# Holding the last output-projection pieces back from the attention loop and issuing them, at lowered priority, behind the final attention PV product at the start of the MLP

A Trainium2 kernel in Tile, reviewed for correctness before it was run.

## The reference

~~~python
import jax, jax.numpy as jnp
from jax import lax
import numpy as np
D_MODEL = 1024
BATCH = 1
SEQ = 1024
DEPTH = 1
HEAD_DIM = 64
ROT_DIM = HEAD_DIM // 4
ROPE_THETA = 500000.0
EPS = 1e-6
NEG = -1e30
A_HEADS = 8
A_PATTERNS = ((128, 1), (512, 4), (2048, 16))
A_BLOCK = 128
B_HEADS = 8
B_KV_HEADS = 2
B_GROUP = B_HEADS // B_KV_HEADS
CMP_LEN = 32
CMP_STRIDE = 16
CMP_HIDDEN = 256
SEL_BLOCK = 64
SEL_TOPK = 8
WIN = 512
NSA_Q_BLOCK = 64
N_BRANCH = 3
A_WIDTH = A_HEADS * HEAD_DIM
B_WIDTH = B_HEADS * HEAD_DIM
KV_WIDTH = B_KV_HEADS * HEAD_DIM
MIX_WIDTH = A_WIDTH + B_WIDTH
IN_SIZES = (A_WIDTH, A_WIDTH, A_WIDTH, B_WIDTH, KV_WIDTH, KV_WIDTH, KV_WIDTH, KV_WIDTH, KV_WIDTH, KV_WIDTH, B_HEADS * N_BRANCH)
IN_WIDTH = 3 * A_WIDTH + B_WIDTH + 6 * KV_WIDTH + B_HEADS * N_BRANCH
D_FF = 4 * D_MODEL
kernel_name = 'hybrid_dilated_nsa_block'
def rms_norm(x, g):
    xf = x.astype(jnp.float32)
    y = xf * lax.rsqrt(jnp.mean(xf * xf, axis=-1, keepdims=True) + EPS)
    return (y * g.astype(jnp.float32)).astype(x.dtype)
def rope_cos_sin(pos):
    inv = ROPE_THETA ** (-jnp.arange(0, ROT_DIM, 2, dtype=jnp.float32) / ROT_DIM)
    ang = pos.astype(jnp.float32)[:, None] * inv[None, :]
    return jnp.cos(ang), jnp.sin(ang)
def apply_rope(x, cos, sin):
    half = ROT_DIM // 2
    xr = x[..., :ROT_DIM].astype(jnp.float32)
    x1, x2 = xr[..., :half], xr[..., half:]
    rot = jnp.concatenate([x1 * cos - x2 * sin, x2 * cos + x1 * sin], axis=-1)
    return jnp.concatenate([rot.astype(x.dtype), x[..., ROT_DIM:]], axis=-1)
def split_columns(proj):
    out, start = [], 0
    for n in IN_SIZES:
        out.append(proj[..., start:start + n])
        start += n
    return out
def to_heads(a, n):
    B, T, _ = a.shape
    return a.reshape(B, T, n, HEAD_DIM).transpose(0, 2, 1, 3)
def masked_softmax(s, mask):
    s = jnp.where(mask, s, NEG)
    m = jnp.max(s, axis=-1, keepdims=True)
    e = jnp.where(mask, jnp.exp(s - m), 0.0)
    den = jnp.sum(e, axis=-1, keepdims=True)
    return e / jnp.maximum(den, 1e-30)
def to_strided(a, dilation, sub_pad):
    B, H, T, hd = a.shape
    a = jnp.pad(a, ((0, 0), (0, 0), (0, sub_pad * dilation - T), (0, 0)))
    return a.reshape(B, H, sub_pad, dilation, hd).transpose(0, 1, 3, 2, 4)
def from_strided(a, T):
    B, H, d, S = a.shape[:4]
    a = jnp.moveaxis(a, 2, 3)
    return a.reshape((B, H, S * d) + a.shape[4:])[:, :, :T]
def dilated_window_attn(q, k, v, window, dilation):
    B, H, T, hd = q.shape
    n_back = window // dilation
    blk = A_BLOCK
    sub = -(-T // dilation)
    nb = -(-sub // blk)
    sub_pad = nb * blk
    qs = to_strided(q, dilation, sub_pad).reshape(B, H, dilation, nb, blk, hd)
    def band(a):
        ab = to_strided(a, dilation, sub_pad).reshape(B, H, dilation, nb, blk, hd)
        prev = jnp.pad(ab[:, :, :, :-1], ((0, 0), (0, 0), (0, 0), (1, 0), (0, 0), (0, 0)))
        return jnp.concatenate([prev, ab], axis=4)
    kb, vb = band(k), band(v)
    s = jnp.einsum('bhrnqd,bhrnkd->bhrnqk', qs, kb, preferred_element_type=jnp.float32) * (hd ** -0.5)
    qi = jnp.arange(blk)[:, None] + blk
    ki = jnp.arange(2 * blk)[None, :]
    dist = qi - ki
    mask = (dist >= 0) & (dist <= n_back) & ((ki >= blk) | (jnp.arange(nb)[:, None, None] > 0))
    s = jnp.where(mask, s, NEG)
    m = jnp.max(s, axis=-1)
    e = jnp.where(mask, jnp.exp(s - m[..., None]), 0.0)
    den = jnp.sum(e, axis=-1)
    o = jnp.einsum('bhrnqk,bhrnkd->bhrnqd', e, vb.astype(jnp.float32)) / den[..., None]
    o = from_strided(o.reshape(B, H, dilation, sub_pad, hd), T)
    m = from_strided(m.reshape(B, H, dilation, sub_pad), T)
    den = from_strided(den.reshape(B, H, dilation, sub_pad), T)
    return o, m, den
def dilated_mixture(q, k, v):
    res = [dilated_window_attn(q, k, v, w, d) for (w, d) in A_PATTERNS]
    m_all = res[0][1]
    for r in res[1:]:
        m_all = jnp.maximum(m_all, r[1])
    num, wsum = 0.0, 0.0
    for o, m, den in res:
        w = den * jnp.exp(m - m_all)
        num = num + w[..., None] * o
        wsum = wsum + w
    return (num / wsum[..., None]).astype(q.dtype)
def compress_tokens(a, pe, w1, w2):
    B, G, T, hd = a.shape
    nc = (T - CMP_LEN) // CMP_STRIDE + 1
    idx = jnp.arange(nc)[:, None] * CMP_STRIDE + jnp.arange(CMP_LEN)[None, :]
    blocks = a[:, :, idx] + pe
    hid = jax.nn.gelu(blocks.reshape(B, G, nc, CMP_LEN * hd) @ w1)
    return hid @ w2
def cmp_sel_overlap(nc, ns):
    c0 = jnp.arange(nc) * CMP_STRIDE
    s0 = jnp.arange(ns) * SEL_BLOCK
    ov = jnp.minimum(c0[:, None] + CMP_LEN, s0[None, :] + SEL_BLOCK) - jnp.maximum(c0[:, None], s0[None, :])
    return jnp.clip(ov, 0, None).astype(jnp.float32) / CMP_LEN
def nsa_attention(q, k_cmp, v_cmp, cmp_end, k_sel, v_sel, k_win, v_win, gates):
    B, G, R, T, hd = q.shape
    scale = hd ** -0.5
    ns = T // SEL_BLOCK
    n_sel = min(SEL_TOPK, ns)
    nqb = T // NSA_Q_BLOCK
    overlap = cmp_sel_overlap(k_cmp.shape[2], ns)
    k_sel_b = k_sel.reshape(B, G, ns, SEL_BLOCK, hd)
    v_sel_b = v_sel.reshape(B, G, ns, SEL_BLOCK, hd)
    pad = ((0, 0), (0, 0), (WIN, 0), (0, 0))
    k_win_p = jnp.pad(k_win, pad)
    v_win_p = jnp.pad(v_win, pad)
    gather_blocks = jax.vmap(jax.vmap(lambda blocks, ids: blocks[ids]))
    sblk = jnp.arange(ns)
    f32 = jnp.float32
    def one_block(b):
        t0 = b * NSA_Q_BLOCK
        qb = lax.dynamic_slice_in_dim(q, t0, NSA_Q_BLOCK, axis=3)
        gb = lax.dynamic_slice_in_dim(gates, t0, NSA_Q_BLOCK, axis=3)
        tpos = t0 + jnp.arange(NSA_Q_BLOCK)
        sc = jnp.einsum('bgrqd,bgcd->bgrqc', qb, k_cmp, preferred_element_type=f32) * scale
        p_cmp = masked_softmax(sc, cmp_end[None, :] <= tpos[:, None])
        o_cmp = jnp.einsum('bgrqc,bgcd->bgrqd', p_cmp, v_cmp.astype(f32))
        imp = jnp.einsum('bgrqc,cs->bgqs', p_cmp, overlap)
        cur = (tpos // SEL_BLOCK)[:, None]
        forced = (sblk == 0) | (sblk == cur) | (sblk == cur - 1)
        score = jnp.where(forced, imp + 2.0, jnp.where(sblk > cur, -1.0, imp))
        _, idx = lax.top_k(score, n_sel)
        kg = gather_blocks(k_sel_b, idx).reshape(B, G, NSA_Q_BLOCK, n_sel * SEL_BLOCK, hd)
        vg = gather_blocks(v_sel_b, idx).reshape(B, G, NSA_Q_BLOCK, n_sel * SEL_BLOCK, hd)
        kpos = (idx[..., None] * SEL_BLOCK + jnp.arange(SEL_BLOCK)).reshape(B, G, NSA_Q_BLOCK, n_sel * SEL_BLOCK)
        ss = jnp.einsum('bgrqd,bgqkd->bgrqk', qb, kg, preferred_element_type=f32) * scale
        p_sel = masked_softmax(ss, (kpos <= tpos[:, None])[:, :, None])
        o_sel = jnp.einsum('bgrqk,bgqkd->bgrqd', p_sel, vg.astype(f32))
        kw = lax.dynamic_slice_in_dim(k_win_p, t0, WIN + NSA_Q_BLOCK, axis=2)
        vw = lax.dynamic_slice_in_dim(v_win_p, t0, WIN + NSA_Q_BLOCK, axis=2)
        kpos_w = t0 - WIN + jnp.arange(WIN + NSA_Q_BLOCK)
        dist = tpos[:, None] - kpos_w[None, :]
        wmask = (dist >= 0) & (dist < WIN) & (kpos_w[None, :] >= 0)
        sw = jnp.einsum('bgrqd,bgkd->bgrqk', qb, kw, preferred_element_type=f32) * scale
        p_win = masked_softmax(sw, wmask)
        o_win = jnp.einsum('bgrqk,bgkd->bgrqd', p_win, vw.astype(f32))
        out = gb[..., 0:1] * o_cmp + gb[..., 1:2] * o_sel + gb[..., 2:3] * o_win
        return out.astype(q.dtype)
    outs = lax.map(one_block, jnp.arange(nqb))
    return outs.transpose(1, 0, 4, 2, 3, 5).reshape(B, T, G * R * hd)
def setup_inputs(seed: int = 0) -> dict:
    key = jax.random.key(seed)
    ks = jax.random.split(key, 16)
    f32 = jnp.float32
    L = DEPTH
    hd = HEAD_DIM
    def nrm(k, shape, fan_in):
        return jax.random.normal(k, shape, f32) * fan_in ** -0.5
    def gain(k, shape):
        return 1.0 + 0.02 * jax.random.normal(k, shape, f32)
    return {
        'x': jax.random.normal(ks[0], (BATCH, SEQ, D_MODEL), f32),
        'norm_mix': gain(ks[1], (L, D_MODEL)),
        'w_in': nrm(ks[2], (L, D_MODEL, IN_WIDTH), D_MODEL),
        'cmp_pe_k': 0.1 * jax.random.normal(ks[3], (L, CMP_LEN, hd), f32),
        'cmp_w1_k': nrm(ks[4], (L, CMP_LEN * hd, CMP_HIDDEN), CMP_LEN * hd),
        'cmp_w2_k': nrm(ks[5], (L, CMP_HIDDEN, hd), CMP_HIDDEN),
        'cmp_pe_v': 0.1 * jax.random.normal(ks[6], (L, CMP_LEN, hd), f32),
        'cmp_w1_v': nrm(ks[7], (L, CMP_LEN * hd, CMP_HIDDEN), CMP_LEN * hd),
        'cmp_w2_v': nrm(ks[8], (L, CMP_HIDDEN, hd), CMP_HIDDEN),
        'g_out_a': gain(ks[9], (L, A_WIDTH)),
        'g_out_b': gain(ks[10], (L, B_WIDTH)),
        'w_out': nrm(ks[11], (L, MIX_WIDTH, D_MODEL), MIX_WIDTH),
        'norm_mlp': gain(ks[12], (L, D_MODEL)),
        'w_up': nrm(ks[13], (L, D_MODEL, D_FF), D_MODEL),
        'w_down': nrm(ks[14], (L, D_FF, D_MODEL), D_FF),
        'norm_final': gain(ks[15], (D_MODEL,)),
    }
def reference(x, norm_mix, w_in, cmp_pe_k, cmp_w1_k, cmp_w2_k, cmp_pe_v, cmp_w1_v, cmp_w2_v, g_out_a, g_out_b, w_out, norm_mlp, w_up, w_down, norm_final):
    B, T, _ = x.shape
    cos, sin = rope_cos_sin(jnp.arange(T))
    nc = (T - CMP_LEN) // CMP_STRIDE + 1
    cmp_end = jnp.arange(nc) * CMP_STRIDE + CMP_LEN - 1
    cos_c, sin_c = rope_cos_sin(cmp_end)
    h_res = x
    for l in range(DEPTH):
        h = rms_norm(h_res, norm_mix[l])
        qa, ka, va, qb, kc, vc, ksl, vsl, kwn, vwn, gl = split_columns(h @ w_in[l])
        qa = apply_rope(to_heads(qa, A_HEADS), cos, sin)
        ka = apply_rope(to_heads(ka, A_HEADS), cos, sin)
        oa = dilated_mixture(qa, ka, to_heads(va, A_HEADS))
        oa = oa.transpose(0, 2, 1, 3).reshape(B, T, A_WIDTH)
        qn = apply_rope(to_heads(qb, B_HEADS), cos, sin).reshape(B, B_KV_HEADS, B_GROUP, T, HEAD_DIM)
        k_cmp = apply_rope(compress_tokens(to_heads(kc, B_KV_HEADS), cmp_pe_k[l], cmp_w1_k[l], cmp_w2_k[l]), cos_c, sin_c)
        v_cmp = compress_tokens(to_heads(vc, B_KV_HEADS), cmp_pe_v[l], cmp_w1_v[l], cmp_w2_v[l])
        k_sel = apply_rope(to_heads(ksl, B_KV_HEADS), cos, sin)
        v_sel = to_heads(vsl, B_KV_HEADS)
        k_win = apply_rope(to_heads(kwn, B_KV_HEADS), cos, sin)
        v_win = to_heads(vwn, B_KV_HEADS)
        gates = jax.nn.sigmoid(gl).reshape(B, T, B_KV_HEADS, B_GROUP, N_BRANCH).transpose(0, 2, 3, 1, 4)
        ob = nsa_attention(qn, k_cmp, v_cmp, cmp_end, k_sel, v_sel, k_win, v_win, gates)
        mixed = jnp.concatenate([rms_norm(oa, g_out_a[l]), rms_norm(ob, g_out_b[l])], axis=-1)
        h_res = h_res + mixed @ w_out[l]
        h = rms_norm(h_res, norm_mlp[l])
        h_res = h_res + jnp.square(jax.nn.relu(h @ w_up[l])) @ w_down[l]
    return rms_norm(h_res, norm_final)
_drawn_inputs = setup_inputs
def setup_inputs(seed=0):
    import zlib
    import numpy as np
    out = dict(_drawn_inputs(seed))
    spreads = {}
    factors = {'cmp_pe_k': 3.361,
     'g_out_a': 18.964,
     'g_out_b': 17.976,
     'norm_mlp': 10.334,
     'norm_final': 8.19}
    for name, (base, spread) in spreads.items():
        noise = np.random.default_rng([zlib.crc32(name.encode()), seed]).standard_normal(out[name].shape)
        drawn = base * np.exp(spread * noise) if base else spread * noise
        out[name] = __import__('jax').numpy.asarray(drawn.astype(out[name].dtype))
    for name, factor in factors.items():
        out[name] = (out[name] * factor).astype(out[name].dtype)
    return out
~~~

## The kernel before

This version passed the check below.

Parts that the change does not touch are left out, as marked.

~~~python
import math
from contextlib import ExitStack, contextmanager
import numpy as np
import concourse.bass as bass
import concourse.tile as tile
from concourse import mybir
F32 = mybir.dt.float32
F32R = mybir.dt.float32r
BF = mybir.dt.bfloat16
FH = mybir.dt.float16
AF = mybir.ActivationFunctionType
OP = mybir.AluOpType
AX = mybir.AxisListType
PSUM = bass.MemoryType.PSUM
T = 1024
D = 1024
NT = 8
KD = 8
HD = 64
DFF = 4096
NEG = -1e30
EPS = 1e-6
PSCALE = 4096.0
P1 = "a0 kv0 qk1 c0 a1 c1 qk2 v1 a2 qk3 kw0 qb0 qb1 a3 X G kb1 Q7 W7 C7 ks0"
CUT = 0
ISS = 0
ORD = [5, 7, 6, 4, 3, 2, 1, 0]
STG = (1, 5, 7, 8, 9)
LATE = 1000
WAITN, WAITA = (3, 4)
WR = 2
WC = 512
X0 = 256
FB = "qr qb ot cs cm oc".split()
RATE = [0.2, 0.5, 0.6, 1.0, 0.3, 0.5, 0.1, 0.6]
DEPA, DEPB = (1, 4)
LOA = "DPP"
HIA = "A"
LOB = "DPP"
HIB = "A"
QS = "AAAA"
CM = 1
WHI = "A"
KS = "AA"
PAA, PAB = (4, 4)
EV = "AAAA"
CH = [("qk", 0), ("v", 0), ("kv", 0), ("qk", 1), ("qk", 2), ("v", 1), ("qk", 3), ("qb", 0), ("qb", 1), ("ks", 0),
      ("kw", 0)]
def build(tc, A, out):
    nc = tc.nc
    es = ExitStack()
    opened = []
    pe, act, dve, pool, sp = nc.tensor, nc.scalar, nc.vector, nc.gpsimd, nc.sync
    @contextmanager
    def later(n):
        tc.cur_priority += n
        yield
# ... lines 58 to 60 left out
    def mkpool(name, bufs=1, side="left", space=None):
        kw = dict(name=name, bufs=bufs, side=side, reuse_waits="tile")
        if space is not None:
            kw["space"] = space
            kw.pop("side")
        cm = tc.tile_pool(**kw)
        p = cm.__enter__()
# ... lines 68 to 85 left out
    def const(name, shape, p=cst):
        t = p.tile(shape, F32, name="c_" + name)
        sp.dma_start(t, A[name])
        return t
    gvec = cst.tile([128, 3, 8], F32, name="gvec")
    gmix, gout, gmlp = gvec[:, 0], gvec[:, 1], gvec[:, 2]
    expo = cst.tile([128, NT], F32, name="expo")
# ... lines 93 to 104 left out
    hh = htp.tile([128, KD, T], F32R, name="hh")
    hl = htp.tile([128, KD, T], F32R, name="hl")
    gate = cs2.tile([128, NT, 24], F32, name="gate")
    ST, V = {}, {}
    OFF = {c: 256 * i for i, c in enumerate(CH)}
    WB = {}
    xtra = {}
    atp = [None]
    def alt(tag, shape, dt, n, per=3):
        p, cnt = xtra.get(tag, (None, 0))
        if p is not None and n:
            xtra[tag] = (p, cnt + 1)
            if cnt % per == per - 1:
                return p.tile(shape, dt, name=tag + "x", bufs=n)
        return (wk if tag == "ns" else atp[0]).tile(shape, dt, name=tag, bufs=dict(ns=3, hl=3, pt=3)[tag])
    def big(name="ns", hl=False):
        if hl:
            return atp[0].tile([128, T], F32, name=name, tag="hl", bufs=3)
        return wk.tile([128, T], F32, name=name, tag="ns", bufs=3)
    VG = {("qk", 0): (0, 256, 256), ("v", 1): (1, 0, 256), ("ks", 0): (2, 128, 128), ("kw", 0): (3, 128, 128)}
    ones = wp.tile([128, 128], F32, name="ones")
    pool.memset(ones, 1.0)
    wsq = wp.tile([128, 4, KD], F32, name="wsq")
    vsc = cs2.tile([128, 4], F32, name="vsc")
    r1v = wp.tile([128, 4, NT], F32, name="r1v")
# ... lines 130 to 145 left out
    def load_w(c, j, w, k, hi=None, lo=None):
        if hi is None:
            hi = wp.tile([128, k, w], F32R, name="wh", bufs=5)
            lo = wp.tile([128, k, w], F32R, name="wl", bufs=5)
        for n, a in enumerate(range(0, w, 256 if k > 1 else w)):
            b = min(w, a + 256) if k > 1 else w
            r = wp.tile([128, k, b - a], F32, name="wr%d" % n, bufs=1 if n else WR)
            sp.dma_start(r, A["w_in"][j * k * 128:(j + 1) * k * 128, OFF[c] + a:OFF[c] + b].rearrange("(k p) c -> p k c", p=128))
            split(hi[:, :, a:b], lo[:, :, a:b], r, eng=WHI[j % len(WHI)] if k > 1 else "A")
            if n == 0:
                t = r
        v_squares(c, j, t)
        return hi, lo
    def rope(x, nh, cos, sin):
        xv = x.rearrange("p (h d) -> p h d", d=HD)
        t1 = wp.tile([128, 4, 16], F32, name="ro1", bufs=2)
        t2 = wp.tile([128, 4, 16], F32, name="ro2", bufs=1)
# ... lines 163 to 171 left out
    ss = cs2.tile([128, NT], F32, name="ss")
    rms = cst.tile([128, 2, NT], F32, name="rms")
# ... lines 174 to 179 left out
    def v_tile():
        v = vp.tile([128, NT, 2, 130], FH, name="v", bufs=3)
        pool.memset(v[:, :, :, 128:129], 1.0)
        return v
    def alloc_out(c):
# ... lines 185 to 187 left out
        if kind in ("qk", "kv") or kind in ("ks", "kw") and c not in ST:
            ST[c] = stp.tile([128, NT, 256], F32, name="st")
# ... lines 190 to 194 left out
    def evac(c, t, ps):
        kind = c[0]
        if t == 0 and kind != "qb":
            alloc_out(c)
        cos, sin = rope_cos[:, t], rope_sin[:, t]
        if kind == "qb":
            s = wp.tile([128, 256], F32, name="vt", bufs=2)
# ... lines 202 to 209 left out
        elif kind == "v":
            v = wp.tile([128, 256], F32, name="vt", bufs=2)
# ... lines 212 to 214 left out
        else:
# ... lines 216 to 218 left out
            v = wp.tile([128, 256], F32, name="vt", bufs=2)
# ... lines 220 to 225 left out
    w0h = w0p.tile([128, KD, 512], F32R, name="w0h")
    w0l = w0p.tile([128, KD, 512], F32R, name="w0l")
    acc = w0p.tile([128, T], F32, name="acc")
    ps0 = [pp.tile([128, 512], F32, name="ps") for _ in range(NT)]
    def load_x(k, cuts):
        t = big()
        for j, s in enumerate(cuts):
            sp.dma_start(t[:, s], A["xT"][k * 128:(k + 1) * 128, s])
            if k == 0 and j == 0:
                load_w(CH[0], 0, 512, 1, w0h[:, 0:1], w0l[:, 0:1])
        for s in cuts:
# ... lines 237 to 242 left out
    def mix(t, k):
        ts = slice(t * 128, (t + 1) * 128)
        pe.matmul(ps0[t], hh[:, k, ts], w0h[:, k], start=k == 0, stop=False)
        pe.matmul(ps0[t], hh[:, k, ts], w0l[:, k], start=False, stop=False)
        pe.matmul(ps0[t], hl[:, k, ts], w0h[:, k], start=False, stop=k == KD - 1)
    sp.dma_start(gvec, A["gvec"])
    for k in range(KD):
# ... lines 250 to 281 left out
    def project(c):
        w = 280 if c[0] == "kw" else 256
        ws = [load_w(c, j, w, 2) for j in range(4)]
        for n, t in enumerate(ORD if c[0] == "qb" else range(NT)):
            ts = slice(t * 128, (t + 1) * 128)
            ps = bank("F", [128, 512], 2)[:, :w]
            for k in range(KD):
                hi, lo = ws[k // 2][0][:, k % 2], ws[k // 2][1][:, k % 2]
                pe.matmul(ps, hh[:, k, ts], hi, start=k == 0, stop=False)
                pe.matmul(ps, hh[:, k, ts], lo, start=False, stop=False)
                pe.matmul(ps, hl[:, k, ts], hi, start=False, stop=k == KD - 1)
            if n == 0 and c in VG:
                v_scale(c, bank("F", [128, 512]))
            evac(c, t, ps)
    BS, BT = 3, 2
    nbank = [dict(S=BS, T=BT, F=2, O=8 - BS - BT - 2), dict(S=BS, T=BT, F=1, O=8 - BS - BT - 1)]
    pst = dict(second=0)
    pst["pool"], ps1_close = mkpool("ps1", space=PSUM)
    def bank(tag, shape, bufs=None):
        if tag == "F" and nbank[pst["second"]]["F"] == 0:
            tag = "O"
        n = nbank[pst["second"]][tag]
        p = pst["pool"] if tag in "OF" else psp
        t = p.tile([128, 512], F32, name=tag, tag=tag, bufs=n)
        if len(shape) == 3:
            return t[:, :shape[1] * shape[2]].rearrange("p (a b) -> p a b", a=shape[1])
        return t[:, :shape[1]]
# ... lines 309 to 313 left out
    def k_stacks(ke, ko, srcs):
        n = len(srcs)
        ps = transposes(srcs)
        for e, o, i in zip(KS, (ke[0:64], ko[64:128]), (0, 64)):
# ... lines 318 to 323 left out
    def q_stacks(qe, qo, q2, srcs):
        n = len(srcs)
        ps = transposes(srcs)
        for e, o, i in zip(QS, (qe[0:64], qo[64:128], qe[64:128], qo[0:64]), (0, 64, 0, 64)):
# ... lines 328 to 333 left out
    def q2_tile(p, name):
        t = p.tile([128, 2, 4, 128], F32R, name=name, bufs=1)
# ... lines 336 to 345 left out
    def st_scores(u):
        n = u["n"]
        if paired(u) and u["e"]:
            nsf = first[0]["nsf"]
            u["hl"] = first[0]["hl"]
        else:
            nsf = u["nsf"] = alt("ns", [128, T], F32, 1)
            HI, LO = (HIB, LOB) if "i" in u else (HIA, LOA)
            u["hl"] = HI[cnt[0] % len(HI)], LO[cnt[0] % len(LO)]
            cnt[0] += 1
        ns = nsf[:, n * 128:] if paired(u) and u["e"] else nsf
        mn = wk.tile([128, 2], F32, name="mn", bufs=4)
        cuts = chunks(n)
        for j, (a, b) in enumerate(cuts):
            ps = bank("S", [128, 512], 3)
            w = (b - a) * 128
            cs = slice(a * 128, b * 128)
            pe.matmul(ps[:, :w], u["q"], u["k"][:, cs], start=True, stop=False)
            diag = "sc" in u and b == n
            u["lastQ"] = pe.matmul(ps[:, :w], u["q2"], u["k"][:, cs], start=False, stop=not diag)
            if diag:
                u["lastQ"] = pe.matmul(ps[:, w - 128:w], identb, tri, start=False, stop=True)
            o, x = ns[:, cs], ps[:, :w]
            if "sc" in u:
                o, x = (y.rearrange("p (b k) -> p b k", k=64) for y in (o, x))
                tab = u["sc"][:, 2 * a:2 * b, None].to_broadcast([128, 2 * (b - a), 64])
            else:
                tab = u["tab"][:, cs]
            u["ttr"] = dve.tensor_tensor_reduce(o, x, tab, -1.0, 3.0e38 if j == 0 else mn[:, 0:1],
                                                op0=OP.add, op1=OP.min, accum_out=mn[:, j:j + 1])
        j = len(cuts) - 1
        if u["hl"][1] == "P":
            (pool if 1 else dve).tensor_scalar(mn[:, j:j + 1], mn[:, j:j + 1], math.log(PSCALE), None, op0=OP.add)
        u["exp"] = act.activation(ns[:, :n * 128], ns[:, :n * 128], AF.Exp, scale=-1.0, bias=mn[:, j:j + 1])
    def st_trans(us):
        u = us[0]
        n = u["n"] * len(us)
        w = n * 128
        hl = alt("hl", [128, 2 * T], FH, 2)
        pt = alt("pt", [128, 16, 128], FH, 1, 4)
        p = u["nsf"][:, :w]
        hi, lo = hl[:, :w], hl[:, w:2 * w]
        sc = 1.0 if u["hl"][1] == "P" else PSCALE
        if u["hl"][0] == "D":
            dve.tensor_scalar(hi, p, sc, None, op0=OP.mult)
        else:
            act.activation(hi, p, AF.Copy, scale=sc)
        if u["hl"][1] == "P":
            pool.tensor_sub(lo, p, hi)
        else:
            dve.scalar_tensor_tensor(lo, p, PSCALE, hi, op0=OP.mult, op1=OP.subtract)
        sp.dma_start_transpose(pt[:, :2 * n], hl[:, :2 * w])
        for k, x in enumerate(us):
            m = k * x["n"]
            x["pt"] = [(pt[:, m + t], pt[:, n + m + t]) for t in range(x["n"])]
    def st_pv(u):
        n = u["n"]
        e = u["e"]
        if e == 0:
            OP2[0] = bank("O", [128, 130]).rearrange("p (a b) -> p a b", a=2)
        pss = OP2[0]
        ps = pss[:, e]
        for t in range(n):
            v = u["v"](t)
            ph, pl = u["pt"][t]
            pe.matmul(ps, ph, v[:, 64:129], start=t == 0, stop=False)
            pe.matmul(ps[:, 0:64], ph, v[:, 0:64], start=False, stop=False)
            pe.matmul(ps, pl, v[:, 64:129], start=False, stop=t == n - 1)
        if e == 0:
            return
        if "ev" in u:
            if EV[u["h"] // 2] == "A":
                act.activation(u["ev"], pss, AF.Copy)
            else:
                dve.tensor_copy(u["ev"], pss)
        else:
            dve.tensor_copy(u["out"], pss[:, :, 0:64])
            dve.tensor_copy(u["den"], pss[:, :, 64:65])
    OP2 = [None]
    pend = []
    def retire(n):
        while len(pend) > n:
            for u in pend.pop(0):
                st_pv(u)
                if "done" in u:
                    u["done"]()
    waiting = []
    def flush():
        while waiting:
            waiting.pop(0)[1]()
    def pinned(u, f):
        with ExitStack() as st:
            for x in ("exp", "ttr", "lastQ")[:ISS]:
                st.enter_context(tc.issue_after(u[x].ins))
            f()
    def attend(u):
        st_scores(u)
        if paired(u) and not u["e"]:
            first[0] = u
        else:
            us = [first[0], u] if paired(u) else [u]
            st_trans(us)
            pend.append(us)
            retire(DEPB if "i" in u else DEPA)
        for job in waiting:
            job[0] -= 1
        due = [job for job in waiting if job[0] <= 0]
        waiting[:] = [job for job in waiting if job[0] > 0]
        for job in due:
            with later(0):
                pinned(u, job[1])
        if "i" in u:
            pump(u)
    ropec = const("ropec", [128, 2, 16], wp)
    ov = const("ov", [128, 16], cs2)
    pec = const("pec", [128, 2, 2, 16], wp)
    kcs = cs2.tile([128, 2, 64], F32R, name="kcs")
    vc = cs2.tile([128, 2, 162], F32, name="vc")
# ... lines 464 to 469 left out
    def compress(kind):
        w2 = wp.tile([128, 2, 64], F32, name="w2", bufs=1)
# ... lines 472 to 476 left out
        c2 = stp.tile([128, 16, 2, 64], F32, name="st")
# ... lines 478 to 529 left out
    def a_pair(hp):
        c = ("qk", hp)
        st = ST[c]
        k = asp.tile([128, 2, NT, 128], F32R, name="ak", bufs=1)
        for a in (0, 4):
            k_stacks(k[:, 0, a:a + 4], k[:, 1, a:a + 4], [st[:, t, 128:256] for t in range(a, a + 4)])
        for a in (4, 0):
            oaw = asp.tile([128, 4, 2, 64], F32, name="oaw", bufs=1)
            den = asp.tile([128, 4, 2], F32, name="dena", bufs=2)
            q = asp.tile([128, 2, 4, 128], F32R, name="aq", bufs=2)
            q2 = aq2
            q_stacks(q[:, 0], q[:, 1], q2, [st[:, t, 0:128] for t in range(a, a + 4)])
            def done(den=den, oaw=oaw, a=a):
                dve.tensor_scalar(den, den, vsc[:, hp // 2:hp // 2 + 1], None, op0=OP.mult)
# ... lines 544 to 547 left out
            for i in range(3, -1, -1):
                for e in range(2):
                    u = dict(q=q[:, e, i], q2=q2[:, e, i], k=k[:, e].rearrange("p a b -> p (a b)"),
                             n=a + i + 1, tab=la[:, (7 - a - i) * 128:],
                             v=lambda t, e=e: V["a", hp][:, t, e], den=den[:, i, :, None], out=oaw[:, i], e=e)
                    if i == 0 and e == 1:
                        u["done"] = done
                    attend(u)
    asp, asp_close = mkpool("asp", side="right")
    la = asp.tile([128, T], F32, name="la")
# ... lines 558 to 564 left out
    ssq = cst.tile([128, NT, 2], F32, name="ssq")
    r2 = cst.tile([128, NT], F32, name="r2")
    gm32 = cst.tile([128, 8], F32, name="gm32")
    dve.tensor_scalar(gm32, gmlp, 32.0, None, op0=OP.mult)
    ssm = cst.tile([128, 2, NT], F32, name="ssm")
    rmm = cst.tile([128, 2, NT], F32, name="rmm")
# ... lines 571 to 575 left out
    def load_wo(ks):
        cuts = [(k, slice(c * 512, (c + 1) * 512)) for k in ks for c in range(2)]
        def step(n):
            if n >= len(cuts):
                return
            k, cs = cuts[n]
            raw = bpp.tile([128, 512], F32, name="wor", bufs=2)
            sp.dma_start(raw, A["w_out"][k * 128:(k + 1) * 128, cs])
            def f():
                if cs.start == 0:
                    wo[k] = tuple(wop.tile([128, T], F32R, name=x, bufs=4) for x in ("woh", "wol"))
# ... lines 587 to 595 left out
    def out_load(i):
        OA[i] = bpp.tile([128, 512], F32, name="oat", bufs=2)
        sp.dma_start(OA[i], oad[i])
        sp.dma_start(hr(i), A["x"][i * 128:(i + 1) * 128, :])
    def out_proj(i, half):
        st = {}
        def prep():
            mh = st["h"] = wop.tile([128, 4, 128], F32R, name="mh", bufs=2)
            ml = st["l"] = wop.tile([128, 4, 128], F32R, name="ml", bufs=2)
            if half == 0:
                s = OA.pop(i)
                act.activation(mh.rearrange("p a b -> p (a b)"), s, AF.Square, accum_out=ssm[:, 0, i:i + 1])
                rms_of(rmm[:, 0, i:i + 1], ssm[:, 0, i:i + 1], 512)
# ... lines 609 to 611 left out
            else:
                s = OB.pop(i).rearrange("p h d -> p (h d)")
            ps = transposes([s[:, j * 128:(j + 1) * 128] for j in range(4)])
            act.activation(mh, ps, AF.Copy)
            dve.tensor_sub(ml, ps, f32(mh))
        def part(c):
            cs = slice(c * WC, c * WC + WC)
            mh, ml = st["h"], st["l"]
            ps = bank("F", [128, 512], 2)[:, :WC]
            for k in range(4):
                wh, wl = wo[half * 4 + k]
                pe.matmul(ps, mh[:, k], wh[:, cs], start=k == 0, stop=False)
                pe.matmul(ps, mh[:, k], wl[:, cs], start=False, stop=False)
                pe.matmul(ps, ml[:, k], wh[:, cs], start=False, stop=k == 3)
            o = hr(i)[:, cs]
            dve.scalar_tensor_tensor(o, ps, rmm[:, half, i:i + 1], o, op0=OP.mult, op1=OP.add)
            if half == 0:
                return
            if c == 0:
                st["q"] = wop.tile([128, T], BF, name="mhq", tag="mh", bufs=2)
            act.activation(st["q"][:, cs], o, AF.Square, accum_out=ssq[:, i, c:c + 1])
            if c == 1:
                r = r2[:, i:i + 1]
# ... lines 635 to 639 left out
    OA = {}
    QB, OC, SB, OT, OB, DEN = {}, {}, {}, {}, {}, {}
    QR = {}
    def fb(i, shape, dt, name, bufs):
        if name in FB:
            n = fbn[name] = fbn.get(name, -1) + 1
            if n % bufs == 0:
                return bqp.tile(shape, dt, name=name + "0", bufs=1)
            bufs -= 1
        return bpp.tile(shape, dt, name=name, bufs=bufs)
    fbn = {}
    Q2 = []
    def q_load(i):
        QR[i] = big("qr0")[:, :512] if i == ORD[0] and "qr" in FB else bpp.tile([128, 512], F32, name="qr", bufs=1)
# ... lines 654 to 660 left out
    def cmp_stages(i):
        st = {}
        def c1():
            q, q2 = QB[i]
            ps = bank("S", [128, 512], 3).rearrange("p (h c) -> p h c", c=64)
            ps = ps.rearrange("p (g j) c -> p j g c", g=2)
            for j in range(4):
                pe.matmul(ps[:, j], identb, cmask[:, i, None, :].to_broadcast([128, 2, 64]), start=True, stop=False)
                for g in range(2):
                    pe.matmul(ps[:, j, g], q2[:, g, j], kcs[:, g], start=False, stop=False)
                    pe.matmul(ps[:, j, g], q[:, g, j], kcs[:, g], start=False, stop=g == 1)
            ps = ps.rearrange("p j g c -> p g j c")
            s = big("cs0")[:, :512].rearrange("p (h c) -> p h c", h=8) if i == ORD[0] and "cs" in FB else bpp.tile([128, 8, 64], F32, name="cs", tag="cs", bufs=1)
            st["s"] = s
            if not CM:
                dve.tensor_add(s.rearrange("p (g j) c -> p g j c", g=2), ps, cmask[:, i, None, None, :].to_broadcast([128, 2, 4, 64]))
            m = fb(i, [128, 1, 8], F32, "cm", 2)
            st["m"] = m
            x = ps if CM else s.rearrange("p (g j) c -> p g j c", g=2)
            dve.tensor_reduce(m[:, 0].rearrange("p (g j) -> p g j", g=2), x, axis=AX.X, op=OP.max)
# ... lines 681 to 683 left out
        def c3():
            s = st["s"].rearrange("p h c -> p (h c)")
            ps = transposes([s[:, j * 128:(j + 1) * 128] for j in range(4)])
            pt = big("cpt0")[:, :512].rearrange("p (h c) -> p h c", h=4) if i == ORD[0] and "cs" in FB else bpp.tile([128, 4, 128], F32, name="cpt", bufs=1)
            act.activation(pt, ps, AF.Copy)
            st["pt"] = pt
        def c4(g):
            if g == 0:
                if i == ORD[0] and "cs" in FB:
                    st["e"] = big("ce0")[:, :648].rearrange("p (g a b) -> p g a b", g=2, a=2)
                else:
                    st["e"] = bpp.tile([128, 2, 2, 162], F32, name="ce", tag="cs", bufs=1)
            ps = bank("O", [128, 512], 1)[:, :324].rearrange("p (a b) -> p a b", a=2)
            for j in range(2):
                pe.matmul(ps[:, j], st["pt"][:, 2 * g + j], vc[:, g], start=True, stop=True)
            act.activation(st["e"][:, g], ps, AF.Copy)
            if g == 0:
                return
            e = st["e"].rearrange("p g a b -> p (g a) b")
            sc = cs2.tile([128, 2, 2, 16], F32, name="csc", bufs=2)
            mx = cs2.tile([128, 8], F32, name="cmx", bufs=2)
            im = cs2.tile([128, 8, 16], F32, name="cim", bufs=1)
            rd = cs2.tile([128, 2, 4, 2], F32, name="crd", bufs=2)
# ... lines 707 to 723 left out
                SB[i, g] = sc[:, 1, g]
        return c1, c3, lambda: c4(0), lambda: c4(1)
    def b_attend(i, br):
        n0 = max(0, i - 4)
        if br == 0:
            OB[i] = wop.tile([128, 8, 64], F32, name="ob", bufs=3)
        def f(br, h):
            g, j = divmod(h, 4)
            q, q2 = QB[i]
            if h == 0:
                OT[i, br] = fb(i, [128, 8, 65], F32, "ot", 2)
            k = kb[br][:, g].rearrange("p a b -> p (a b)")
            a, n = (0, i + 1) if br == 0 else (n0, i + 1 - n0)
            u = dict(i=i, h=h, q=q[:, g, j], q2=q2[:, g, j], k=k[:, a * 128:], n=n,
                     v=lambda t: V["kw" if br else "ks"][:, a + t, g], ev=OT[i, br][:, h - 1:h + 1], e=h % 2)
            if br:
                u["tab"] = wint[:, (5 - n) * 128:]
            else:
                u["sc"] = SB[i, g]
            return u
        for h in range(8):
            u = f(br, h)
            if h == 7:
                u["done"] = lambda: b_done(i, br)
            attend(u)
    def b_done(i, br):
        o = OT[i, br]
        d = DEN[i, br] = cs2.tile([128, 8], F32, name="den", bufs=4)
        dve.tensor_scalar(d, o[:, :, 64], vsc[:, 2 + br:3 + br], None, op0=OP.mult)
        dve.reciprocal(d, d)
        pool.tensor_mul(d, d, gate[:, i].rearrange("p (h b) -> p b h", b=3)[:, 1 + br])
        pool.tensor_mul(o[:, :, 0:64], o[:, :, 0:64], d[:, :, None].to_broadcast([128, 8, 64]))
        pool.tensor_add(OC[i] if br else OB[i], o[:, :, 0:64], OC[i])
        if br == 0:
            finalize(i)
    fin = set()
    def finalize(i):
        fin.add(i)
        act.activation(OT[i, 0][:, :, 0:64], OB[i], AF.Square, accum_out=ssm[:, 1, i:i + 1])
        rms_of(rmm[:, 1, i:i + 1], ssm[:, 1, i:i + 1], 512)
    pieces = []
    credit = [0.0]
    P0 = P1.replace("+", " ").split()
    def push(i, half):
        for n, f in enumerate(out_proj(i, half)):
            pieces.append((half, i, n, f))
    def pump(u):
        credit[0] += RATE[ORD.index(u["i"])]
        while credit[0] >= 1 and pieces:
            half, i, n, f = pieces[0]
            if half == 0 and n > 0 and len(done) < 4 or half == 1 and (len(done) < 8 or i not in fin and n == 0):
                credit[0] = min(credit[0], 1)
                return
            pieces.pop(0)
            if f is not None:
                with later(100):
                    pinned(u, f)
            credit[0] -= 1
    kb = [None, None]
    for step in P0:
        if step == "X":
            retire(0)
            asp_close()
            kbp, kbp_close = mkpool("kbp", side="right")
            kb[1] = kbp.tile([128, 2, NT, 128], F32R, name="kb")
            bqp, bqp_close = mkpool("bqp", side="right")
            wint = bqp.tile([128, 640], BF, name="wint")
            identb = bqp.tile([128, 128], BF, name="identb")
            wtmp = big()
            sp.dma_start(wtmp[:, :640], A["win"])
            dve.tensor_copy(wint, wtmp[:, :640])
            tri = wint[:, 512:640]
            dve.tensor_copy(identb, ident)
            cmask = bqp.tile([128, NT, 64], BF, name="cmask")
            ctmp = big()
            addt = bqp.tile([128, NT, 16], F32, name="addt")
            Q2.append(q2_tile(bqp, "qb20"))
            sp.dma_start(ctmp[:, :512], A["cmask"].rearrange("p a b -> p (a b)"))
            dve.tensor_copy(cmask.rearrange("p a b -> p (a b)"), ctmp[:, :512])
            sp.dma_start(addt, A["addt"])
            continue
        if step == "G":
            dve.tensor_scalar(gate, gate, 1.0, None, op0=OP.add)
            dve.reciprocal(gate, gate)
            continue
        if step == "Q7":
            q_load(ORD[0])
            q_build(ORD[0])
            continue
        if step == "W7":
            b_attend(ORD[0], 1)
            continue
        if step == "C7":
            for f in cmp_stages(ORD[0]):
                f()
            continue
        k, j = step[:-1], int(step[-1])
# ... lines 821 to 826 left out
        else:
            with later(LATE):
                project((k, j))
    wp_close()
    ht_close()
    wop, wop_close = mkpool("wop")
    ps1_close()
    pst["pool"], ps3_close = mkpool("ps3", space=PSUM)
    pst["second"] = 1
    hres += [stp.tile([128, 2, T], F32, name="st") for j in range(4)]
    bpp, bpp_close = mkpool("bpp", side="right")
# ... lines 838 to 840 left out
    kb[0] = bpp.tile([128, 2, NT, 128], F32R, name="kb0")
# ... lines 842 to 845 left out
    if "C7" not in P0:
        for f in cmp_stages(ORD[0]):
            f()
    credit[0] = 0.0
    eng = dict(P=mybir.EngineType.PE, A=mybir.EngineType.Activation, D=mybir.EngineType.DVE, G=mybir.EngineType.Pool, S=mybir.EngineType.SP)
    ms = tc.manual_schedule(engines={eng[x] for x in ""}) if "" else ExitStack()
    ms.__enter__()
    for i in ORD:
        push(i, 0)
    pieces.append((2, 0, 0, lambda: load_wo(range(4, 8))))
    for i in ORD:
        push(i, 1)
# ... lines 858 to 880 left out
    NP = DFF // 256
    h2p, h2_close = mkpool("h2p", side="right")
    mr, mr_close = mkpool("mr", side="right")
    XN = ("B11", "B21", "B22", "T1", "T2", "T3", "T4")
    XH, XL = ({x: h2p.tile([128, 4, 512], F32R, name=x + y) for x in XN} for y in "hl")
    XOF = {1: "B11", 2: "B21", 3: "B22", 4: "T4", 5: "T1", 6: "T2", 7: "T3"}
    sso = cst.tile([128, NT, 4], F32, name="sso")
    e2 = cst.tile([128, NT], F32, name="e2")
    H0 = 1 - ORD[-1] // 4
    H1 = 1 - H0
    TO = [h * 4 + t for h in (H0, H1) for t in range(4)]
    W, RW, WD, RD, U = {}, {}, {}, {}, {}
    ml = [None]
    def small(tag, dt=F32, name=None):
        p = mr if tag in ("cA", "cB", "r2", "r3") else ml[0]
        return p.tile([128, 512], dt, name=name or tag, tag=tag, bufs=1)
# ... lines 897 to 900 left out
    def w_split(g, n, slot, src):
        if g < NP:
            t = (mr if slot in "ab" else ml[0]).tile([128, 2, 4, 128], F32R, name="w" + slot, tag="w" + slot, bufs=1)
            W[g, n] = t
            s = src.rearrange("p (k c) -> p k c", k=4)
            split(t[:, 0], t[:, 1], s)
    def w_prep(g, first=False):
        if g >= NP:
            return []
# ... lines 910 to 930 left out
    def d_split(g, q):
        j, c = q % 2, q // 2
        if c == 0:
            WD[g, j] = ml[0].tile([128, 2, D], F32R, name="dn", bufs=2)
        t = WD[g, j][:, :, c * 512:c * 512 + 512]
        split(t[:, 0], t[:, 1], RD.pop((g, q)))
    def prod(g, n, ps, ks=range(4)):
        x, w = XOF[n], W[g, n]
        for k in ks:
            xh, xl = XH[x][:, k], XL[x][:, k]
            pe.matmul(ps, w[:, 0, k], xh, start=k == 0, stop=False)
            pe.matmul(ps, w[:, 0, k], xl, start=False, stop=False)
            pe.matmul(ps, w[:, 1, k], xh, start=False, stop=k == 3)
    UT = {(0, 0): ("v0", "v1"), (1, 0): ("v2", "v3"), (0, 1): ("u0", "u1"), (1, 1): ("u2", "u3")}
    def c_done(g, f, h, a):
# ... lines 946 to 985 left out
    def down(g, t, last):
        ts = slice(t % 4 * 128, t % 4 * 128 + 128)
        h = TO.index(t) // 4
        end = last and t == TO[-1]
        cuts = [slice(0, 512), slice(512, 768), slice(768, 1024)] if end else [slice(0, 512), slice(512, 1024)]
        o = hr(t)
        for n, cs in enumerate(cuts):
            ps = bank("S", [128, 512])[:, :cs.stop - cs.start]
            for j in range(2):
                uh, ul = U[g, j, h]
                wd = WD[g, j]
                pe.matmul(ps, uh[:, ts], wd[:, 0, cs], start=j == 0, stop=False)
                pe.matmul(ps, uh[:, ts], wd[:, 1, cs], start=False, stop=False)
                pe.matmul(ps, ul[:, ts], wd[:, 0, cs], start=False, stop=j == 1)
            dve.scalar_tensor_tensor(o[:, cs], ps, r2[:, t:t + 1], o[:, cs], op0=OP.mult, op1=OP.add)
            if last:
                yt = fin["y"][TO.index(t) % 2]
                act.activation(fin["j"][:, cs], o[:, cs], AF.Square, accum_out=sso[:, t, n:n + 1])
                (dve if end or n else pool).tensor_mul(yt[:, cs], o[:, cs], fin["g"][:, cs])
        if last:
            r = sso[:, t, 3:4]
            dve.tensor_reduce(r, sso[:, t, :len(cuts)], axis=AX.X, op=OP.add)
            dve.tensor_scalar(r, r, 1.0 / D, e2[:, t:t + 1], op0=OP.mult, op1=OP.add)
            pool.tensor_tensor(r, r, expo[:, :1], op=OP.pow)
            rows = out[t * 128:(t + 1) * 128]
            if end:
                for n, cs in enumerate((slice(0, 512), slice(512, 1024))):
                    dve.tensor_scalar(o[:, cs], yt[:, cs], r, None, op0=OP.mult)
                    (act if n else sp).dma_start(rows[:, cs], o[:, cs])
            else:
                act.activation(o, yt, AF.Copy, scale=r)
                sp.dma_start(rows, o)
    def h2_ps(h, k):
        ps = transposes([hr(h * 4 + t)[:, k * 128:(k + 1) * 128] for t in range(4)])
        return ps.rearrange("p a b -> p (a b)")
    def h2_first(k):
        x = "B11" if k < 4 else "B21"
        split(XH[x][:, k % 4], XL[x][:, k % 4], h2_ps(H0, k), scale=gm32[:, k:k + 1])
    def h2_second(j):
        raw = ml[0].tile([128, 4, 512], F32, name="wdx", tag="dn", bufs=2)
        T1, T2, T3, T4 = (raw[:, n] for n in range(4))
        ps = h2_ps(H1, j)
        g = gm32[:, j:j + 1]
        act.activation(T3, ps, AF.Copy, scale=g)
        dve.scalar_tensor_tensor(T1, ps, g, f32(XH["B11"][:, j]), op0=OP.mult, op1=OP.subtract)
        dve.tensor_sub(T1, T1, f32(XL["B11"][:, j]))
        ps = h2_ps(H1, j + 4)
        g = gm32[:, j + 4:j + 5]
        dve.scalar_tensor_tensor(T2, ps, g, T1, op0=OP.mult, op1=OP.subtract)
        dve.scalar_tensor_tensor(T3, ps, g, T3, op0=OP.mult, op1=OP.subtract)
        split(XH["B22"][:, j], XL["B22"][:, j], ps, scale=g)
        pool.tensor_sub(T4, T2, f32(XH["B21"][:, j]))
        dve.tensor_sub(T4, T4, f32(XL["B21"][:, j]))
        for x, t, e in (("T2", T2, dve), ("T3", T3, pool), ("T4", T4, dve), ("T1", T1, pool)):
            act.activation(XH[x][:, j], t, AF.Copy)
            e.tensor_sub(XL[x][:, j], t, f32(XH[x][:, j]))
    for blk, tag in enumerate(("cA", "r3", "r2", "cB")):
        w_load(0, blk, tag)
    w_split(0, 1, "a", RW[0, 0])
    w_split(0, 2, "b", RW[0, 1])
    rest = len(pieces)
    for n in range(rest):
        pieces.pop(0)[3]()
        for k in range(n * KD // rest, (n + 1) * KD // rest):
            h2_first(k)
    wop_close()
    ml[0], ml_close = mkpool("mlq")
    y = {1: bank("F", [128, 512]), 2: bank("O", [128, 512]), 6: bank("O", [128, 512])}
    prod(0, 1, y[1])
    prod(0, 2, y[2])
    for f in w_prep(0, True):
        f()
    w_split(0, 5, "a", RW[0, 2])
    w_split(0, 3, "b", RW[0, 1])
    for q in range(2):
        d_load(0, q)
    for blk, tag in enumerate(("cA", "r3", "r2", "cB")):
        w_load(1, blk, tag)
    c1 = small("u0", name="c1")
    c11 = small("u1", name="c11")
    act.activation(c1, y[1], AF.Copy)
    dve.tensor_add(c11, y[2], c1)
    for n in (7, 4, 5):
        y[n] = bank("S", [128, 512])
    y[3] = bank("F", [128, 512])
    for j in range(5):
        if j < 4:
            h2_second(j)
        if j:
            for n in (6, 7, 4) if j > 2 else (6, 7, 4, 3, 5):
                prod(0, n, y[n], ks=(j - 1,))
    for n in (5, 3):
        prod(0, n, y[n], ks=(2, 3))
    c_done(0, 0, 0, c11)
    c12 = small("x", name="c12")
    dve.tensor_add(c12, y[6], c1)
    c22, c21 = small("u0", name="c22"), small("u1", name="c21")
    dve.tensor_add(c22, y[7], c12)
    dve.scalar_tensor_tensor(c21, y[4], -1.0, c22, op0=OP.mult, op1=OP.add)
    c_done(0, 1, 0, c21)
    for q in range(4):
        if q == 2:
            for p in range(2, 4):
                d_load(0, p)
        d_split(0, q)
    late = c_rest(0, y, c12, c22)
    dve.tensor_mul(e2, r2, r2)
    dve.tensor_scalar(e2, e2, EPS, None, op0=OP.mult)
    fin = {}
    for g in range(NP):
        last = g == NP - 1
        if g:
            late = up(g)
        if last:
            fin["g"] = mr.tile([128, D], F32, name="gfin", tag="wa", bufs=1)
            sp.dma_start(fin["g"], A["gfin"].to_broadcast([128, D]))
            fin["y"] = [p.tile([128, D], F32, name="y", tag=x, bufs=1) for p, x in ((mr, "wb"), (ml[0], "wc"))]
            fin["j"] = ml[0].tile([128, D], F32, name="sqj", tag="we", bufs=1)
        else:
            late += w_prep(g + 1)
        for i, t in enumerate(TO):
            down(g, t, last)
            if late:
                late.pop(0)()
            if i == 4 and not last:
                for q in range(4):
                    d_load(g + 1, q)
    return finish()
def arrange(I):
# ... lines 1115 to 1117 left out
    R = {}
# ... lines 1119 to 1141 left out
    R["ropec"] = np.tile(np.stack([rc, rs], 1), (2, 1, 1))
# ... lines 1143 to 1148 left out
    R["ov"] = np.tile(w, (2, 1)).astype(np.float32)
    pe = np.stack([f("cmp_pe_k")[0], f("cmp_pe_v")[0]])
    R["pec"] = np.tile(pe.reshape(2, 16, 2, 64).transpose(3, 0, 2, 1), (2, 1, 1, 1))
# ... lines 1152 to 1165 left out
def kernel(**inputs):
    import concourse.bacc as bacc
    from concourse.bass_utils import run_bass_kernel_spmd
    arrays = arrange(inputs)
    nc = bacc.Bacc("TRN2", target_bir_lowering=False, num_devices=1)
    aps = {n: nc.dram_tensor("in_%s_dram" % n, a.shape, mybir.dt.from_np(a.dtype), kind="ExternalInput").ap()
           for n, a in arrays.items()}
    o = nc.dram_tensor("out_0_dram", (1, T, D), F32, kind="ExternalOutput").ap()
    with tile.TileContext(nc, schedule_with_timeline_sim=True) as tc:
        build(tc, aps, o[0])
    r = run_bass_kernel_spmd(nc, [{"in_%s_dram" % n: a for n, a in arrays.items()}], core_ids=[0])
    return r.results[0]["out_0_dram"]
~~~

## The change

The output projection is cut into pieces that `pump` slips between attention units. This version stops the pump when five pieces remain, so that both column halves of the second-to-last token tile join the three pieces of the last tile in the drain loop before the MLP. Those two halves are placed behind the last PV matmul with `tc.issue_after` and given a later priority. TensorE then finishes attention first and has independent matmuls to run while the last tile is normalised and transposed.

~~~diff
--- before.py
+++ after.py
@@ -409,9 +409,9 @@
             v = u["v"](t)
             ph, pl = u["pt"][t]
             pe.matmul(ps, ph, v[:, 64:129], start=t == 0, stop=False)
             pe.matmul(ps[:, 0:64], ph, v[:, 0:64], start=False, stop=False)
-            pe.matmul(ps, pl, v[:, 64:129], start=False, stop=t == n - 1)
+            pst["pv"] = pe.matmul(ps, pl, v[:, 64:129], start=False, stop=t == n - 1)
         if e == 0:
             return
         if "ev" in u:
             if EV[u["h"] // 2] == "A":
@@ -768,9 +768,9 @@
         for n, f in enumerate(out_proj(i, half)):
             pieces.append((half, i, n, f))
     def pump(u):
         credit[0] += RATE[ORD.index(u["i"])]
-        while credit[0] >= 1 and pieces:
+        while credit[0] >= 1 and len(pieces) > 5:
             half, i, n, f = pieces[0]
             if half == 0 and n > 0 and len(done) < 4 or half == 1 and (len(done) < 8 or i not in fin and n == 0):
                 credit[0] = min(credit[0], 1)
                 return
@@ -1043,10 +1043,15 @@
         w_load(0, blk, tag)
     w_split(0, 1, "a", RW[0, 0])
     w_split(0, 2, "b", RW[0, 1])
     rest = len(pieces)
+    assert rest == 5
     for n in range(rest):
-        pieces.pop(0)[3]()
+        with ExitStack() as st:
+            if n < 2:
+                st.enter_context(tc.issue_after(pst["pv"].ins))
+                st.enter_context(later(400))
+            pieces.pop(0)[3]()
         for k in range(n * KD // rest, (n + 1) * KD // rest):
             h2_first(k)
     wop_close()
     ml[0], ml_close = mkpool("mlq")
~~~

## The check

The check is the build for the chip, then a run in the instruction-level simulator with its race detector on. The run must end, and the outputs must be finite and agree with the reference within bounds. The ways it can end:

A. it passes
B. a data race: two accesses to the same memory (SBUF, PSUM or DRAM) that nothing orders, a PSUM bank conflict among them
C. a semaphore race: a wait that different increments can meet, or an increment or clear that is not ordered with a wait and can change what the wait sees
D. deadlock or hang: instructions wait on each other for ever, whether the build finds the cycle, the simulator stops, or the run times out
E. NaN or inf turns up in an output or on the way
F. wrong values: finite, but they differ from the reference by more than the check allows
G. a read of memory that was never written or still holds another tile's data, or an access out of bounds
H. the build refuses the kernel: no space, an operand or instruction that the hardware rules do not allow, or a check of the builder such as low-precision accumulation
I. the chip stops the program with an error

## The review, before the run

**What moves.** No arithmetic changes. Two `part` calls for tile 1 leave `pump` for the drain loop, and two scheduling hints are added.

**Does `assert rest == 5` hold?** This is the newest hard stop.
- The visible closures suggest three pieces per `out_proj`: `prep`, `part(0)` and `part(1)`. The return line itself is not shown.
- The list is then 24 + 1 + 24 = 49 pieces. It ends with tile 1 (`prep`, two parts) and tile 0 (`prep`, two parts).
- Popping at length 6 removes tile 1's `prep` and leaves its two parts plus tile 0's three pieces. That matches `if n < 2`.

**Is there enough credit?** Eight pumps for tile 5 after the reset and 16 for each other tile give 1.6 + 8 + 9.6 + 16 + 4.8 + 8 + 1.6 + 9.6 = 59.2. The target is 44 pops. Caps while `len(done)` blocks lose some credit, and the delay in `load_wo` is not shown.

**Can tile 1's `prep` be popped in time?**
- It needs `finalize(1)`. With `DEPB` = 4, tile 1's last unit retires after four more pending entries.
- That is by head 7 of tile 0's window branch if units are paired, and earlier otherwise.
- At least eight further pumps at 0.6 remain, and one pop is enough.
- Tile 0's pieces could never be pumped before its late finalize, so three leftovers were the natural count before. The assertion holds if the old count was five or fewer.

**None entries.** The old drain loop already called `pieces.pop(0)[3]()` without a test on tile 0's half-1 list. Tile 1's list has the same form.

**Is `pst["pv"]` the right instruction?** Each `st_pv` overwrites it. Tile 0's `prep` reads `OB`, whose data come from the last retire, so every PV is traced before the drain loop. `.ins` on a matmul result is the form `pinned` uses. `ISS = 0` means that path never ran here, so `issue_after` is the least exercised call.

**Cycle through the new edge.** The edge makes later-traced PE matmuls follow an earlier-traced one. A deadlock would need the last PV to wait on something the held parts release.
- Bank `F` has one slot in the second phase. Its visible order from the drain loop on is part, part, part, part, `y[1]`, `y[3]`, all after PV.
- Bank `O` is used by `c4` and PV, then by `y[2]` and `y[6]`.
- Tag `mh` has two slots, in the order mh(1), mhq(1), mh(0), mhq(0). mh(0) waits for tile 1's second part, which needs only `F`.
- `prep(0)` may hold a transpose bank meanwhile. The held parts need no transpose bank, so they proceed. No cycle found.

**Priority inversion at `wop_close()`.** The `mlq` tiles reuse that space. They wait for the `wop` tiles' releases, whatever the +400. The parts depend on nothing in `mlq`.

**Data ordering.**
- `h2_first` reads `hr(4..7)`, because `H0 = 1 - ORD[-1] // 4` is 1. The held parts write `hr(1)`, which the MLP first reads in `h2_second`, after all pieces are traced.
- `r2` and `ssq` of tile 1 are consumed later, through tracked dependencies.
- The NoSync edge adds order and removes no semaphore.

**Loop split.** With `rest = 5`, the `h2_first` ranges are 0–1, 1–3, 3–4, 4–6 and 6–8. All eight are covered once.

**PSUM accumulation.** By the Trainium skill's PSUM page, a group's opening matmul clears the written bits of its whole bank in the quadrants it touches. Each part has its own full-bank `F` tile, and its group runs from `k == 0` to `k == 3` as before. The PV groups are unchanged apart from keeping the return value.

**Names.** `fin` is still the set while `pump` runs, and `fin = {}` comes later. The drain loop's `st` shadows nothing that a closure needs.

**Least trust:** `assert rest == 5`, because the `load_wo` pacing is hidden. Next is a slot deadlock from the new edge and priority.

Chances: A 84%, B 2%, C 1%, D 4%, E 1%, F 1%, G 1%, H 6%, I 0%.

Forecast: A

## The result

The version passed the check. It also gave the right result on a Trainium2 chip.

## Which parts matter

Each of these was run through the same check:

- the change without its part at lines 772 to 772 (from `while credit[0] >= 1 and pieces:`) of the kernel before: was refused by the build ("AssertionError:  /   line 1180, in kernel: build(tc, aps, o[0]) /   line 1047, in build: assert rest == 5")
- the change without its part at lines 1047 to 1048 (from `for n in range(rest):`) of the kernel before: passed the check

## Why

The change keeps every matmul, operand and accumulation flag. It alters which pieces are left at the drain loop and where two of them sit in TensorE's order, so the risks are a count, an order and slots.

**The count.** `while credit[0] >= 1 and len(pieces) > 5:` cannot pop below five. The assertion therefore fails upward only, if the pump stalls early.

- The visible closures give three pieces per `out_proj`, so 24 + 1 + 24 = 49.
- The last six are tile 1's `prep` and two parts, then tile 0's three.
- The pop at length six removes tile 1's `prep`. `if n < 2` then selects exactly tile 1's two parts.
- That pop needs tile 1 in `fin`. `DEPB` is 4, so tile 1's last entry retires once four more entries are pending. The pump after that retire, and the later ones at rate 0.6, can then take it.

The run with the old loop condition decides this: the build refused it with "assert rest == 5". Popping decisions are the same in both versions until five pieces remain. The full version reaches five, so the old condition must have gone on to fewer. The refusal does not print the number; three is the natural one. By the same assertion, a threshold of 4 would be refused if the pump reaches four, and a threshold of 6 would be refused for certain (not run).

**The edge.** `st.enter_context(tc.issue_after(pst["pv"].ins))` puts the held parts' TensorE instructions behind the last traced PV product. `st_pv` overwrites `pst["pv"]` at each product. The drain loop is traced after tile 0's finalize, which needs every PV of tile 0. The holder, PV, is thus earlier in code and the waiter, the held part, later.

A cycle would need PV to wait, directly or through other instructions, for the held parts. PV writes tag `O`; the parts write tag `F`. The parts release `F`, `mh` and `ml`, none of which PV takes.

**Slots.** `F` has one bank in the second phase: `dict(S=BS, T=BT, F=1, ...)`. From the drain loop on, its visible users in code order are four parts, then `y[1]`, then `y[3]`. Tag `mh` has two slots; tile 0's `mh` can wait for tile 1's last part, which needs no transpose bank and so can proceed.

**Data.** The held parts update `hr(1)`. With `ORD[-1]` equal to 0, `H0` is 1, so `h2_first` reads tiles 4 to 7. The MLP first reads tile 1 in `h2_second`, traced after all pieces. `mlq` tiles that reuse `wop` space wait for its tiles to be released, whatever the priority.

**What the second run shows.** Without the new loop body the check still passed. Holding the pieces back passes by itself, and the edge and `later(400)` are not needed to pass.

**Not settled.** No run measures speed. The return list of `out_proj`, the rest of `load_wo` and the code that empties `pend` are left out, so the credit total is argued and not fully counted. Whether the second run kept the assertion is not clear from its description.

## On a chip

The version also gave the right result on a Trainium2 chip, so no question of correctness is known to remain for that run. Whether the new order saves time there is not shown by anything above.

## The review in hindsight

The forecast was right. The deciding step was counting the list from its end: the pop at length six takes tile 1's `prep` and "leaves its two parts plus tile 0's three pieces", which fits both the assertion and `if n < 2`.

The review named `assert rest == 5` as the place of least trust. The run with the old loop condition was refused at exactly that line. Its condition, "The assertion holds if the old count was five or fewer", also fits: the old count turns out to be below five.

The credit sum, 59.2 against 44 pops, leaves out the losses from the cap. The review said so and did not lean on it alone; it added that tile 1's `prep` becomes ready with several pumps left.

Its second worry, a slot deadlock from the edge and the priority, was left as a doubt; naming the banks and slots each side takes found no cycle. The pass agrees with that. No real flaw stands out.

## What to carry to other kernels

When a change moves work from a paced queue to a drain loop, check the pacing limit and the loop's index test together, counting the queue from its end. Here a run with the old limit failed the new count at build time. For an added ordering edge, place both ends in code order and list the slots and banks each side takes and frees; look for any chain, direct or through other instructions, slots or an engine's queue, by which the earlier end waits for the later one. An assertion on the count turns a silent mismatch into a build refusal.
